# A change to a kernel

A Trainium2 kernel in raw Bass. Each change is traced through the code before it is run; then its result is given, and at the end why.

## The inputs

From the reference program:

~~~python
D_MODEL = 1024
BATCH = 1
SEQ = 256
DEPTH = 2
HEAD_DIM = 64
MIX_WIDTH = D_MODEL
MOBA_HEADS = 6
MLSTM_HEADS = 4
SWA_Q_HEADS = 6
SWA_KV_HEADS = 2
MOBA_WIDTH = MOBA_HEADS * HEAD_DIM
MLSTM_WIDTH = MLSTM_HEADS * HEAD_DIM
SWA_Q_WIDTH = SWA_Q_HEADS * HEAD_DIM
SWA_KV_WIDTH = SWA_KV_HEADS * HEAD_DIM
MOBA_BLOCK = 256
MOBA_TOPK = 3
MOBA_Q_CHUNK = 64
MLSTM_CHUNK = 64
CONV_WIDTH = 4
SWA_WINDOW = 128
ROPE_THETA = 10000.0
D_FF = 4 * D_MODEL
NORM_EPS = 1e-6
IN_SPLITS = (MOBA_WIDTH, MOBA_WIDTH, MOBA_WIDTH, SWA_Q_WIDTH, SWA_KV_WIDTH, SWA_KV_WIDTH, 2 * MLSTM_WIDTH, MLSTM_WIDTH, MLSTM_WIDTH, MLSTM_HEADS, MLSTM_HEADS)
IN_WIDTH = sum(IN_SPLITS)
GRID_W = 64
CTX_LEN = 256
N_Q_HEADS = 8
N_KV_HEADS = 2
GQA_GROUP = N_Q_HEADS // N_KV_HEADS
ATTN_WIDTH = N_Q_HEADS * HEAD_DIM
KV_WIDTH = N_KV_HEADS * HEAD_DIM
CONV_GROUPS = 4
CONV_WIDTH_2 = CONV_GROUPS * 64
CONV_K = 3
FOURIER_GROUPS = 4
FOURIER_GROUP_DIM = 64
N_BRANCHES = 3
D_FF_2 = 4 * D_MODEL
Q_BLOCK = 128
def setup_inputs(seed=0):
    out = dict(first_inputs(seed))
    for name, value in second_inputs(seed + 1).items():
        if name != "x":
            out[name + "_2"] = value
    return out
def setup_inputs(seed=0):
    import zlib
    import numpy as np
    out = dict(_drawn_inputs(seed))
    spreads = {}
    factors = {'conv_b': 4.109,
     'igate_b': 41.654,
     'mlstm_norm': 4.577,
     'moba_q_norm': 8.0,
     'moba_k_norm': 8.0,
     'swa_q_norm': 8.0,
     'swa_k_norm': 8.0,
     'swa_sinks': 3.645,
     'ctx_2': 8.0,
     'c_ctx_2': 3.045,
     'b_mod_2': 4.688,
     'g_norm1_2': 4.441,
     'g_norm2_2': 3.526,
     'g_q_2': 8.0,
     'g_k_2': 8.0}
    for name, (base, spread) in spreads.items():
        noise = np.random.default_rng([zlib.crc32(name.encode()), seed]).standard_normal(out[name].shape)
        drawn = base * np.exp(spread * noise) if base else spread * noise
        out[name] = __import__('jax').numpy.asarray(drawn.astype(out[name].dtype))
    for name, factor in factors.items():
        out[name] = (out[name] * factor).astype(out[name].dtype)
    return out
~~~

## The kernel

This version passes the check below. Parts that the changes do not touch are left out, as marked.

~~~python
from contextlib import ExitStack
from itertools import islice
import numpy as np
import concourse.bass as bass
from concourse import mybir
F32 = mybir.dt.float32
F32R = mybir.dt.float32r
ALU = mybir.AluOpType
ACT = mybir.ActivationFunctionType
AX_X = mybir.AxisListType.X
P = 128
D = 1024
KT = D // P
S = 256
# ... lines 15 to 35 left out
RAW_N, HL_N = 6, 4
# ... lines 37 to 109 left out
NTH = {c: i for i, c in enumerate(SPLITS)}
# ... lines 111 to 122 left out
K_BD = K_CL + 4 * S
K_W = K_BD + 256
def shape_constants():
# ... lines 126 to 137 left out
    ang = np.arange(S, dtype=np.float32)[:, None] * inv[None, :]
    inv2 = (np.float32(10000.0) ** (-np.arange(16, dtype=np.float32) / np.float32(16))).astype(np.float32)
    rows = np.repeat(np.arange(S // 64, dtype=np.float32)[:, None] * inv2, 64, axis=0)
    cols = np.tile(np.arange(64, dtype=np.float32)[:, None] * inv2, (S // 64, 1))
# ... lines 142 to 147 left out
    k = np.arange(S)
    w = 2 * np.pi * ((k[:, None] * k[None, :]) % S) / S
    for f, fn in enumerate((np.cos, np.sin)):
        v = (fn(w) / 16.0).astype(np.float32).reshape(NT, P, S)
        for n in range(NT):
            t[:, K_CL + f * 2 * S + n * S:K_CL + f * 2 * S + (n + 1) * S] = v[n]
# ... lines 154 to 159 left out
def build(nc, a, out):
    with ExitStack() as ctx:
        at = [16512]
        def sb(name, shape, dt=F32, where=None):
            size = 4 * int(np.prod(shape[1:]))
            offset = at[0] if where is None else where
            if where is None:
                at[0] += (size + 31) // 32 * 32
            return nc.alloc_sbuf_tensor_at(name, shape, dt, offset=offset)
        def sem(name):
            return ctx.enter_context(nc.semaphore(name))
        at_raw = at[0]
        RAW = sb("RAW", [P, RAW_N, CW])
        HI = sb("HI", [P, HL_N, CW], F32R)
        LO = sb("LO", [P, RAW_N, CW], F32R, at_raw)
        X = sb("X", [P, NT, D])
# ... lines 176 to 181 stand in the diff
        Z = sb("Z", [P, NT, ZW])
        QKT = sb("QKT", [P, NSL // 2, S])
        GN = sb("GN", [P, DEPTH, 4, DH])
        at[0] = at_z + 32768
        at_pm = at[0]
        PM = sb("PM", [P, 2, 512])
# ... lines 188 to 197 left out
        C32 = sb("C32", [P, KT, 32])
# ... lines 199 to 218 left out
        SCL = sb("SCL", [P, DEPTH, 2, KT, 2])
# ... lines 220 to 225 left out
        XP = sb("XP", [P, 4, S + 3])
        CV = sb("CV", [P, 4, S])
# ... lines 228 to 230 left out
        V65 = sb("V65", [P, NT, ML_H, DH + 1], F32, at_ah)
# ... lines 232 to 236 left out
        U2 = sb("U2", [P, 2, 512], F32, at_pm)
        RL = sb("RL", [P, 2, 512], F32, at_pt)
        DG = sb("DG", [P, NT, ML_H, P], F32, at_ptm)
        SG = sb("SG", [P, 4, S], F32, at_ptm)
        SO = sb("SO", [P, NT, ML_H * DH], F32, at_ptm)
        HIDH = sb("HIDH", [P, 2, 4, S], F32R, at_z)
        HIDL = sb("HIDL", [P, 2, 4, S], F32R, at_z + 8192)
# ... lines 244 to 246 left out
        A12 = sb("A12", [P, 2, 2, S], F32, at_yn)
        YT = sb("YT", [P, QH // 2, S], F32, at_yn + 4096)
        UB = sb("UB", [P, 3, 2, S], F32, at_pm)
# ... lines 250 to 257 left out
        QT2 = sb("QT2", [P, 4, S])
        KTB = sb("KTB", [P, 2, 2 * S])
# ... lines 260 to 262 left out
        CXP = sb("CXP", [P, 2, S + 2])
        YC = sb("YC", [P, 2, S])
        YF = sb("YF", [P, 2, S])
# ... lines 266 to 270 left out
        PS = ctx.enter_context(nc.psum_tensor("PS", [P, 8, 512], F32))
# ... lines 272 to 277 left out
        s_used = sem("chunk_used")
        s_gfree = sem("group_evacuated")
        s_ufree = sem("ubank_evacuated")
# ... lines 281 to 326 left out
        s_ms3 = sem("mlstm_scores")
        s_mp = sem("mlstm_probs")
        s_mt = sem("mlstm_transposed")
        s_mtc = sem("mlstm_transposed_copied")
        s_mo = sem("mlstm_output")
        s_h = sem("mlstm_h")
# ... lines 333 to 338 stand in the diff
        s_hl = sem("hidden_low")
        s_out = sem("result_written")
        s_ctx = sem("ctx_loaded")
        s_scl = sem("norm_scales")
        s_pad = sem("conv_pads")
        s_sq2 = sem("qk2_squares")
# ... lines 345 to 381 left out
        def mlp_chunks(up, down, l):
            for i in range(4):
                for j in (2 * i, 2 * i + 1):
                    for h in range(2):
                        yield tiled(up, l, 0, KT, 512 * j + 256 * h, 256), KT, 256
# ... lines 387 to 396 left out
        def chunks1(l):
            w = a["w_in"]
            yield from mod_chunks(LAYERS[l].m_in)
            yield tiled(w, l, 0, KT, C_GATE, 8), KT, 8
            for c in (C_LQK, C_LQK + 256):
                yield tiled(w, l, 0, KT, c, 256), KT, 256
            yield from halves(w, l, 0)
            for c in (512, C_LV + ML_H * DH):
                yield tiled(w, l, 0, KT, c, 256), KT, 256
            for c in (768, 1280):
                yield from halves(w, l, c)
            yield tiled(w, l, 0, KT, C_LV, 256), KT, 256
# ... lines 409 to 413 left out
        def chunk_words(c):
            return KT * 8 if c in NARROW else CW
        def chunks2(q):
            w, l = a["w_in_2"], q.layer
            if q.mini:
                yield tiled(w, l, 0, KT, B_K, 256), KT, 256
            yield from mod_chunks(q.m_in)
            for c in (0, 256, 512, B_F):
                yield tiled(w, l, 0, KT, c, 256), KT, 256
            yield from halves(w, l, B_Q)
            yield tiled(w, l, 0, KT, B_K, 256), KT, 256
# ... lines 425 to 433 left out
            for j in range(2):
                yield from halves(a["w_o_2"], l, 512 * j)
            chunks = mlp_chunks(a["w_ff1_2"], a["w_ff2_2"], l)
            yield next(chunks)
            yield from mod_chunks(q.m_mlp)
# ... lines 439 to 444 stand in the diff
            return norm_scale(e.q, 0, e.stream)
        def norm_scale(q, n, stream):
            return (lambda k: SCL[:, q.layer, n, k, stream:stream + 1],
                    lambda k: MOD[:, q.layer, M_SH[n] + k, stream:stream + 1])
        def pair_of(k):
# ... lines 450 to 454 left out
        def _(sp):
            sp.dma_start(X[:, :, :], a["x"][0].rearrange("(t p) d -> p t d", p=P)).then_inc(s_xin, 16)
            def load(c, src, kt, n):
                if c >= RAW_N:
                    sp.wait_ge(s_used, c - RAW_N + 1 + HL_N)
# ... lines 460 to 494 left out
        def _(pool):
# ... lines 496 to 507 left out
            nc.gpsimd.memset(CXP[:, :, S + 1:S + 2], 0.0).then_inc(s_pad, 1)
# ... lines 509 to 517 left out
        def _(act):
            def cast(dst, src):
                return nc.scalar.copy(dst, src)
            chain = [0]
            def link(ins):
                chain[0] += 1
                ins.then_inc(s_av, 1)
                act.wait_ge(s_av, chain[0])
# ... lines 526 to 540 left out
            def parameters():
                act.wait_ge(s_par, 1)
                cast(PAR[:, 0:120], PS[:, 6, 0:120])
                cast(PAR[:, 128:236], PS[:, 7, 0:108]).then_inc(s_parc, 1)
# ... lines 545 to 547 left out
            def split(c):
                act.wait_ge(s_raw[c % RAW_N], 16 * (c // RAW_N + 1))
                i = NTH[c]
                if i >= HL_N:
                    act.wait_ge(s_used, SPLITS[i - HL_N] + 1 + HL_N)
                n = chunk_words(c)
                cast(HI[:, i % HL_N, 0:n], RAW[:, c % RAW_N, 0:n]).then_inc(s_hi, 1)
# ... lines 555 to 569 left out
            def high(n, scale=None, shift=None, steps=range(4)):
                for s in steps:
                    act.wait_ge(s_tp, n + s - steps[0] + 1)
                    dst = AH[:, 2 * s:2 * s + 2, :].rearrange("p a n -> p (a n)")
                    if scale is None:
                        cast(dst, PS[:, 6 + s % 2, :]).then_inc(s_thi, 1)
# ... lines 576 to 585 left out
                    else:
                        link(last)
                        cast(dst, TMP[:, s % 2, :]).then_inc(s_thi, 1)
            def copy_group(pair, c, dst, n):
                act.wait_ge(s_used, c + 1 + HL_N)
                for t in range(NT):
                    last = cast(dst[:, t, :], PS[:, 2 * pair + t, 0:n])
# ... lines 593 to 596 left out
            def rows_out(m, banks):
                if m.here:
                    for j in range(m.groups):
                        act.wait_ge(s_used, m.at(2 * j + 1) + 1 + HL_N)
                        cast(ROWS[:, j, :], PS[:, banks[j], :]).then_inc(s_mrow, 1)
                    for j in range(2, m.n):
                        ahead(m.at(j))
            def mlp(q, c, u, late=NO_SLOT):
# ... lines 605 to 610 stand in the diff
                                act.wait_ge(s_ctx, 16)
                            sum_squares(CTX if e.stream else X)
                        if e and i == 3 and j == 5:
                            act.wait_ge(s_hl, 16 * q + 16)
                            act.wait_ge(s_scl, 2 * e.q.layer + 1)
                            high(e.t, *scaled_by(e), steps=(0, 1))
# ... lines 617 to 624 stand in the diff
                        if i == 0 and j == 0:
                            rows_out(late, (0,))
            for l in range(DEPTH):
                L = LAYERS[l]
                c0, g0, u0, t0, h0 = L.c_in, GR1 * l, UC1 * l, 3 * l, 12 * l
                if l == 0:
# ... lines 631 to 644 left out
                for k in range(9):
# ... lines 646 to 648 left out
                    if k in (1, 2):
                        act.wait_ge(s_used, c0 + k + 1 + HL_N)
                        j = k - 1
                        cast(XP[:, 2 * j:2 * j + 2, 3:3 + S],
                             PS[:, 4 + j, :].rearrange("p (a n) -> p a n", a=2)).then_inc(s_ufree, 1)
                    if k == 1:
                        act.wait_ge(s_ga, l + 1)
                        link(nc.scalar.activation(GT1[:, :, :], GT1[:, :, :], ACT.Exp))
# ... lines 657 to 677 left out
                def turned(j):
                    w = 512 if j < 5 else 256
                    act.wait_ge(s_qt, 6 * l + j + 1)
                    cast(QKT[:, 2 * j:2 * j + w // 256, :].rearrange("p a n -> p (a n)"),
                         PS[:, 6 + QT_BANK[j], 0:w]).then_inc(s_qtc, 1)
                def weights_turned(j):
                    act.wait_ge(s_mt, 3 * l + j + 1)
                    cast(PTM[:, j, :, :].rearrange("p a n -> p (a n)"), PS[:, 3, :]).then_inc(s_mtc, 1)
# ... lines 686 to 692 left out
                def heads_out(pair):
                    act.wait_ge(s_o, 6 * l + pair + 1 + 1)
                    col = 2 * DH * pair if pair < MOBA_H // 2 else 2 * DH * pair + DH * ML_H
                    for j in range(2):
                        last = cast(YN[:, :, col + DH * j:col + DH * j + DH],
                                    PS[:, 2, 128 * j:128 * j + 128].rearrange("p (t d) -> p t d", t=2))
                    last.then_inc(s_oe, 1)
                def rows_kept(j):
                    act.wait_ge(s_used, L.m_o.c + 2 * j + 2 + HL_N)
                    cast(ROWS4[:, j, :], PS[:, 3, :]).then_inc(s_mrow, 1)
# ... lines 703 to 719 left out
                cast(V65[:, :, :, DH:DH + 1], ONES[:, 0:NT * ML_H].rearrange("p (t h d) -> p t h d", t=NT, d=1))
                cast(V65[:, :, :, 0:DH],
# ... lines 722 to 725 left out
                cast(QK[:, :, NQK + 1, :], QK[:, :, NQK - 2, :]).then_inc(s_qsw, 1)
# ... lines 727 to 749 left out
                act.wait_ge(s_used, L.c_o + 2 + 1 + HL_N)
                high(4 * t0 + 8, gain, steps=(0, 1))
                ahead(L.c_o + 3)
                act.wait_ge(s_used, L.c_o + 3 + 1 + HL_N)
# ... lines 754 to 795 left out
            for q in PASSES:
# ... lines 797 to 812 left out
                def heads_out2(m):
                    act.wait_ge(s_o2, 8 * q.p + 2 * m + 2 + 1)
                    cast(YT[:, m, :], PS[:, 2, 0:S]).then_inc(s_oe2, 1)
# ... lines 816 to 829 left out
                if q.mini:
                    act.wait_ge(s_qk2, q.qk)
                    cast(QK2[:, :, 10, :], QK2[:, :, 9, :])
                    cast(QK2[:, :, 11, :], QK2[:, :, 8, :]).then_inc(s_qw2, 1)
                rows_out(q.m_in, q.mod_banks)
                qt0 = 3 * q.p + (1 if q.mini else 0)
                for k in range(19):
                    ahead(q.ck(k))
                    if MOD_K < k <= MOD_K + q.m_o.n and k % 2:
                        j = (k - MOD_K) // 2 - 1
                        act.wait_ge(s_used, q.m_o.at(2 * j + 1) + 1 + HL_N)
                        cast(ROWS[:, j % 2, :], PS[:, 3, :]).then_inc(s_mrow, 1)
                    if k == 18:
                        act.wait_ge(s_yc, q.p + 1)
                        act.wait_ge(s_fyc, q.p + 1)
                        act.wait_ge(s_used, q.ck(17) + 1 + HL_N)
                        cast(AH[:, 0:2, :], YC[:, :, :])
                        cast(AH[:, 2:4, :], YF[:, :, :]).then_inc(s_yh, 1)
                    if k == 0 and not q.mini:
                        act.wait_ge(s_gfree, q.g + 2)
                    if k < 3:
                        act.wait_ge(s_used, q.ck(k) + 1 + HL_N)
                        cast(UB[:, k, :, :].rearrange("p a n -> p (a n)"), PS[:, 4 + (q.u + k) % 2, :]).then_inc(s_ufree, 1)
# ... lines 853 to 868 left out
                    if k == 7:
                        act.wait_ge(s_fy, q.p + 1)
                        cast(YF[:, :, :].rearrange("p a n -> p (a n)"), PS[:, 6, :]).then_inc(s_fyc, 1)
                    if k == 10:
                        act.wait_ge(s_qk2, q.qk + 1)
                        cast(QK2[:, :, 10, :], QK2[:, :, 9, :])
                        cast(QK2[:, :, 11, :], QK2[:, :, 8, :]).then_inc(s_qw2, 1)
# ... lines 876 to 880 left out
                    if k >= 8 and k % 2 == 0:
                        j = k // 2 - 4
                        act.wait_ge(s_used, q.ck(k) + 1 + HL_N)
# ... lines 884 to 894 left out
                cast(AH[:, 4:8, :], YT[:, :, :]).then_inc(s_ath, 1)
# ... lines 896 to 920 left out
        def _(dve):
            chain = [0]
            def link(ins):
                chain[0] += 1
                ins.then_inc(s_dv, 1)
                dve.wait_ge(s_dv, chain[0])
            tt, ts, stt = nc.vector.tensor_tensor, nc.vector.tensor_scalar, nc.vector.scalar_tensor_tensor
            for s, n in ((s_used, HL_N), (s_gfree, 2), (s_ufree, 2), (s_tlo, 2), (s_qtc, 2), (s_sm, 2), (s_pt, 2), (s_pe, 2), (s_o, 1), (s_oe, 1),
                         (s_qc2, 2), (s_x2, 2), (s_t2, 2), (s_p2, 2), (s_o2, 1), (s_oe2, 1)):
                dve.sem_inc(s, n)
            def split(c):
                dve.wait_ge(s_hi, NTH[c] + 1)
                n = chunk_words(c)
                tt(LO[:, c % RAW_N, 0:n], RAW[:, c % RAW_N, 0:n], HI[:, NTH[c] % HL_N, 0:n].bitcast(F32),
# ... lines 935 to 938 left out
            def norm(n, m, src):
                dve.wait_ge(s_ss, n + 1)
                stt(MS[:, 0:2], SSQ[:, 0, :], EPS, SSQ[:, 1, :], ALU.add, ALU.add).then_inc(s_ms, 1)
                dve.wait_ge(s_rs, m + 1)
                for t in range(NT):
                    last = ts(YN[:, t, :], src[:, t, :], RS[:, t:t + 1], None, ALU.mult)
                last.then_inc(s_src, 1)
            def low(n, scale=None, shift=None, steps=range(4)):
                for s in steps:
                    d = 2 * s
                    hi = AH[:, d:d + 2, :].rearrange("p a n -> p (a n)").bitcast(F32)
                    lo = AL[:, d:d + 2, :].rearrange("p a n -> p (a n)")
                    dve.wait_ge(s_thi, n + s - steps[0] + 1)
                    full = PS[:, 6 + s % 2, :] if scale is None else TMP[:, s % 2, :]
                    if scale is not None and shift is not None and vector_scales(s, shift):
                        for j in range(2):
                            last = ts(TMP[:, s % 2, 256 * j:256 * j + 256], PS[:, 6 + s % 2, 256 * j:256 * j + 256],
                                      scale(d + j), shift(d + j), ALU.mult, ALU.add)
                        link(last)
                    if scale is not None and shift is None:
                        for j in range(2):
                            last = stt(lo[:, 256 * j:256 * j + 256], PS[:, 6 + s % 2, 256 * j:256 * j + 256],
                                       scale(d + j), hi[:, 256 * j:256 * j + 256], ALU.mult, ALU.subtract)
                        last.then_inc(s_tlo, 1)
                    else:
                        tt(lo, full, hi, ALU.subtract).then_inc(s_tlo, 1)
            def inverse_variance(n, m):
                dve.wait_ge(s_ss, n + 1)
                stt(MS[:, 0:2], SSQ[:, 0, :], EPS, SSQ[:, 1, :], ALU.add, ALU.add).then_inc(s_ms, 1)
                dve.wait_ge(s_rs, m + 1)
                tt(VAR[:, :], RS[:, 0:NT], RS[:, 0:NT], ALU.mult).then_inc(s_src, 1)
            def add_group(c, half, res=X, gate=None, g=None, var=None):
                dve.wait_ge(s_used, c + 1 + HL_N)
                cols = slice(512 * half, 512 * half + 512)
                src = [PS[:, 2 * half + t, :] for t in range(NT)]
                if gate is not None:
# ... lines 975 to 977 left out
                    link(last)
                    src = [TM[:, t, :] for t in range(NT)]
                for t in range(NT):
                    if var is None:
                        last = tt(res[:, t, cols], src[t], res[:, t, cols], ALU.add)
                    else:
                        last = stt(res[:, t, cols], src[t], var[:, t:t + 1], res[:, t, cols], ALU.mult, ALU.add)
# ... lines 985 to 989 left out
            def mod_column(g, bank):
                l, k = g // 12, 4 * (g % 12)
                tt(MOD[:, l, k:k + 4, :], PS[:, bank, 0:8].rearrange("p (c s) -> p c s", s=2),
                   PAR[:, 128 + 48 * l + k:132 + 48 * l + k].unsqueeze(2).to_broadcast((P, 4, 2)),
                   ALU.add).then_inc(s_modc, 1)
# ... lines 995 to 999 left out
            def norm_scales(l, n):
                dve.wait_ge(s_modc, 12 * l + 4 + 6 * n)
                g = PAR[:, 32 + 16 * n + 8 * l:40 + 16 * n + 8 * l].unsqueeze(2).to_broadcast((P, KT, 2))
                last = stt(SCL[:, l, n, :, :], MOD[:, l, M_SC[n]:M_SC[n] + 8, :], 1.0, g, ALU.add, ALU.mult)
                if n == 0:
                    last = ts(GQ2[:, l, 0, :], GQ2[:, l, 0, :], ISC, None, ALU.mult)
                last.then_inc(s_scl, 1)
                dve.wait_ge(s_scl, 2 * l + n + 1)
            def mlp(q, c, u, m, later=None):
# ... lines 1009 to 1014 stand in the diff
                        if e and i == 2 and j == 4:
                            if e.stream:
                                norm_scales(e.q.layer, 0)
                            norm(e.norm, e.pow, CTX if e.stream else X)
                        if e and i == 3 and j == 5:
                            low(e.t, *scaled_by(e), steps=(0, 1))
                        if e and i == 3 and j > 5:
                            low(e.t + j - 4, *scaled_by(e), steps=(j - 4,))
                        if j < 4:
# ... lines 1024 to 1032 stand in the diff
                        if i == 0 and j == 1:
                            mod_out(m, (0,))
            norm(0, 0, X)
            split(0)
            low(0, lambda k: PAR[:, k:k + 1])
            for c in range(1, SPLIT_LEAD):
                split(c)
            dve.wait_ge(s_row, 16 * N_ROWS)
            link(ts(NSK[:, :, :], SK[:, :, :], -1.0, None, ALU.mult))
            dve.wait_ge(s_cs, 1)
            link(nc.vector.memset(C32[:, :, :], 0.0))
            tt(C32[:, :, 0:2].rearrange("p k s -> p s k"), PAR[:, 64:80].rearrange("p (s k) -> p s k", s=2),
               SGC[:, :].rearrange("p (s k) -> p s k", s=2), ALU.mult).then_inc(s_c4, 1)
            for l in range(DEPTH):
                L = LAYERS[l]
# ... lines 1048 to 1059 left out
                def qk_squares(r):
                    q, z, n, _ = parts(r)
                    dve.wait_ge(s_sq, 2 * l + r + 1)
                    link(nc.vector.tensor_reduce(MS[:, 0:2 * n].rearrange("p (t h) -> p t h", t=NT), q, AX_X, ALU.add))
                    ts(MS[:, 0:2 * n], MS[:, 0:2 * n], 1.0 / DH, EPS, ALU.mult, ALU.add).then_inc(s_ms, 1)
                def qk_norm(r):
# ... lines 1066 to 1068 left out
                    link(tt(q, z, rs.to_broadcast((P, NT, n, DH)), ALU.mult))
# ... lines 1070 to 1073 left out
                    link(last)
                def qk_sin(r):
# ... lines 1076 to 1079 left out
                    link(tt(z[:, :, :, 32:64], q[:, :, :, 0:32], b, ALU.mult))
                def qk_cos(r):
# ... lines 1082 to 1084 left out
                    link(tt(q2, q2, cos.to_broadcast((P, NT, 2 * n, 32)), ALU.mult))
                    tt(q[:, :, :, 0:32], q[:, :, :, 0:32], z[:, :, :, 0:32], ALU.subtract)
                    tt(q[:, :, :, 32:64], q[:, :, :, 32:64], z[:, :, :, 32:64], ALU.add).then_inc(s_qk, 1)
                def convolve(*js):
                    wc = lambda j, q: PAR[:, 80 + 16 * l + 4 * j + q:81 + 16 * l + 4 * j + q]
                    for j in js:
                        for q in range(4):
                            if j == 0:
                                last = ts(CV[:, q, :], XP[:, q, 0:S], wc(0, q), PAR[:, 112 + 4 * l + q:113 + 4 * l + q],
                                          ALU.mult, ALU.add)
                            else:
                                last = stt(CV[:, q, :], XP[:, q, j:j + S], wc(j, q), CV[:, q, :], ALU.mult, ALU.add)
                        last.then_inc(s_cv, 1) if j == 3 else link(last)
                zero_m, caus = CT[:, K_M:K_M + 128], CT[:, K_M + 128:K_M + 256]
                f = G8[:, :, 4:8]
                for k in range(9):
                    ahead(c0 + k)
                    if k == 1:
                        dve.wait_ge(s_gfree, g0 + 3)
                        link(tt(G8[:, :, :], Z[:, :, Z_GATE:ZW], IFB[:, l:l + 1, :].to_broadcast((P, NT, 8)), ALU.add))
                        stt(GT1[:, :, :], f, -1.0, f, ALU.mult, ALU.min).then_inc(s_ga, 1)
                        mod_out(L.m_in, (2, 3))
                    if k == 2:
                        dve.wait_ge(s_gl, l + 1)
                        stt(GT2[:, :, :], f, 0.0, GT1[:, :, :], ALU.min, ALU.subtract).then_inc(s_lf, 1)
                    if k == 3:
                        dve.wait_ge(s_b, l + 1)
                        link(nc.vector.tensor_copy(BS[:, :, :], PS[:, 6, 0:8].rearrange("p (t h) -> p t h", t=NT)))
                        link(tt(ES[:, :, :], G8[:, :, 0:4], BS[:, :, :], ALU.subtract))
# ... lines 1114 to 1117 left out
                        dve.wait_ge(s_ufree, u0 + 2 + 2)
# ... lines 1119 to 1121 left out
                    if k == 5:
                        convolve(3)
                        dve.wait_ge(s_eb, l + 1)
                        for j in range(3):
                            m = (zero_m if j == 1 else caus).unsqueeze(1).to_broadcast((P, ML_H, P))
                            last = tt(ME[:, j, :, :], PS[:, 6 + j // 2, :].rearrange("p (h n) -> p h n", h=ML_H), m,
                                      ALU.add)
                        link(last)
                        link(nc.vector.tensor_reduce(RMX[:, :, :], ME[:, :, :, :], AX_X, ALU.max))
                    if k == 6:
                        link(tt(RMX[:, 1, :], RMX[:, 1, :], RMX[:, 2, :], ALU.max))
# ... lines 1133 to 1137 left out
                        tt(GT2[:, :, :], BS[:, :, :], RR[:, :, :], ALU.add).then_inc(s_mem, 1)
# ... lines 1139 to 1161 left out
                def maxima(pair):
                    for h in (2 * pair, 2 * pair + 1):
# ... lines 1164 to 1168 left out
                        nc.vector.tensor_tensor_reduce(PM[:, h % 2, 128:384], PS[:, 4 + h % 2, 128:384], old, 1.0, -3e38,
                                                       ALU.add, ALU.max, MX[:, h % 2, 1:2]).then_inc(s_sm, 1)
                        dve.wait_ge(s_sm, h0 + h + 1 + 2)
                        if h < MOBA_H:
                            ts(NB[:, h, :], MX[:, h % 2, :], -ISC, None, ALU.mult).then_inc(s_nb, 1)
# ... lines 1174 to 1214 left out
                ts(MS[:, 0:8], MS[:, 0:8], 1.0 / DH, EPS, ALU.mult, ALU.add).then_inc(s_ms, 1)
# ... lines 1216 to 1222 left out
                tt(SKE[:, :, :], NB[:, 6:12, :], SK[:, l, :].unsqueeze(2).to_broadcast((P, 6, 2)),
                   ALU.add).then_inc(s_ske, 1)
# ... lines 1225 to 1235 left out
                for j in range(4):
                    g = L.m_o.g + j
                    tt(MOD[:, g // 12, 4 * (g % 12):4 * (g % 12) + 4, :],
                       PS[:, 3, 8 * j:8 * j + 8].rearrange("p (c s) -> p c s", s=2),
                       PAR[:, 128 + 48 * (g // 12) + 4 * (g % 12):132 + 48 * (g // 12) + 4 * (g % 12)].unsqueeze(2)
                       .to_broadcast((P, 4, 2)), ALU.add).then_inc(s_modc, 1)
# ... lines 1242 to 1255 left out
            def head_squares(q, n, h1):
# ... lines 1257 to 1260 left out
                ts(MS[:, 0:w], MS[:, 0:w], 1.0 / DH, EPS, ALU.mult, ALU.add).then_inc(s_ms, 1)
            def head_norm(q, m, h1, signal):
# ... lines 1263 to 1272 left out
                last.then_inc(s_qk2, 1) if signal else link(last)
            def merge_step(q, t, n):
# ... lines 1275 to 1277 left out
                else:
                    dve.wait_ge(s_used, q.ck((19, 19, 20, 20, 21, 22)[n]) + 1 + HL_N)
# ... lines 1280 to 1282 left out
                stt(dst, ga, 1.0, PS[:, MERGE_BANK[q.step(t, n) % 4], :], ALU.add, ALU.mult).then_inc(s_mf, 1)
# ... lines 1284 to 1290 left out
            def output_step(q, t, half, R):
                if t == 0:
                    dve.wait_ge(s_bg, 10 * q.p + 8 + half + 1)
                else:
                    dve.wait_ge(s_used, q.c_o + 2 * half + 1 + 1 + HL_N)
# ... lines 1296 to 1299 left out
                tt(R[:, t, cols], TM[:, half, :], R[:, t, cols], ALU.add).then_inc(s_mx, 1)
            def merged_low(q, t):
                for b in range(2):
                    part = slice(4 * b, 4 * b + 4), slice(128 * t, 128 * t + 128)
                    dve.wait_ge(s_th, q.tile(0, t, b) + 1)
                    tt(AL[:, part[0], part[1]], PS[:, 6 + b, :].rearrange("p (a n) -> p a n", a=4),
                       AH[:, part[0], part[1]].bitcast(F32), ALU.subtract).then_inc(s_tl, 1)
            def normed_low(q, t, scale, shift):
# ... lines 1308 to 1312 left out
                for b in range(2):
                    part = slice(4 * b, 4 * b + 4), slice(128 * t, 128 * t + 128)
                    dve.wait_ge(s_th, q.tile(1, t, b) + 1)
                    tt(AL[:, part[0], part[1]], TMP[:, b, :].rearrange("p (a n) -> p a n", a=4),
                       AH[:, part[0], part[1]].bitcast(F32), ALU.subtract).then_inc(s_tl, 1)
            def tile_norm(q, t, R):
                dve.wait_ge(s_ms2, 2 * q.p + t + 1)
                stt(MS[:, t:t + 1], SSQ[:, 0, t:t + 1], EPS, SSQ[:, 1, t:t + 1], ALU.add, ALU.add).then_inc(s_ms, 1)
                dve.wait_ge(s_rs, q.pow + 2 + t + 1)
                ts(YN[:, t, :], R[:, t, :], RS[:, t:t + 1], None, ALU.mult).then_inc(s_nt, 1)
            for q in PASSES:
# ... lines 1324 to 1352 left out
                for k in range(19):
# ... lines 1354 to 1362 left out
                    if k == 18:
                        dve.wait_ge(s_yh, q.p + 1)
                        tt(AL[:, 0:2, :], YC[:, :, :], AH[:, 0:2, :].bitcast(F32), ALU.subtract)
                        tt(AL[:, 2:4, :], YF[:, :, :], AH[:, 2:4, :].bitcast(F32), ALU.subtract).then_inc(s_yl, 1)
                    if k == 3:
                        dve.wait_ge(s_ufree, q.u + 3 + 2)
# ... lines 1369 to 1383 left out
                    if k == 8 and q.stream == 0:
# ... lines 1385 to 1394 left out
                        tt(qk[:, :, :, 32:64], qk[:, :, :, 32:64], z[:, :, :, 32:64], ALU.add).then_inc(s_qk2, 1)
# ... lines 1396 to 1406 left out
                tt(AL[:, 4:8, :], YT[:, :, :], AH[:, 4:8, :].bitcast(F32), ALU.subtract).then_inc(s_atl, 1)
# ... lines 1408 to 1436 left out
        def _(pe):
# ... lines 1438 to 1442 left out
            def transposes(source, n, src, steps=range(4), m=NO_SLOT, banks=(4, 5), first=0, free=0):
# ... lines 1444 to 1449 left out
                for s in range(len(steps)):
# ... lines 1451 to 1453 left out
                    for k in range(2):
                        for t in range(NT):
                            col = 128 * (2 * (s + first) + k)
                            last = nc.tensor.transpose(PS[:, 6 + (s + first) % 2, 256 * k + 128 * t:256 * k + 128 * t + 128],
# ... lines 1458 to 1473 left out
            def arrived(c):
                pe.wait_ge(s_lo, NTH[c] + 1)
            def slot(c, kt, n):
                hi = HI[:, NTH[c] % HL_N, 0:kt * n].rearrange("p (a n) -> p a n", a=kt)
                lo = LO[:, c % RAW_N, 0:kt * n].rearrange("p (a n) -> p a n", a=kt)
                return hi, lo
            def tokens_out(c, bank, kt, n, ah, al, first, last, ts=None, tile=0, tiles=range(NT)):
                arrived(c)
                hi, lo = slot(c, kt, n)
                for t in tiles:
                    o = PS[:, bank + t, 0:n]
                    for j in range(kt):
                        if t == 0:
                            tile_split(ts, tile + j)
                        th, tl = ah[:, j, 128 * t:128 * t + 128], al[:, j, 128 * t:128 * t + 128]
                        mm(o, th, hi[:, j, :], start=first and j == 0, stop=False)
                        mm(o, th, lo[:, j, :], start=False, stop=False)
                        ins = mm(o, tl, hi[:, j, :], start=False, stop=last and j == kt - 1)
                if NT - 1 in tiles:
                    ins.then_inc(s_used, 1)
            def feature_part(c, bank, q, ks, ts=None):
                hi, lo = slot(c, KT, 256)
                o = PS[:, bank, 256 * q:256 * q + 256]
                for j in ks:
                    tile_split(ts, j)
                    wh, wl = hi[:, j, 128 * q:128 * q + 128], lo[:, j, 128 * q:128 * q + 128]
                    mm(o, wh, AH[:, j, :], start=j == 0, stop=False)
                    mm(o, wh, AL[:, j, :], start=False, stop=False)
                    ins = mm(o, wl, AH[:, j, :], start=False, stop=j == KT - 1)
                return ins
            def first_features(c, u, ts, free):
                for j in range(2):
                    pe.wait_ge(s_ufree, u + j + 1)
                    arrived(c + j)
                    feature_part(c + j, 4 + (u + j) % 2, 0, range(0, 4), ts if j == 0 else None)
                residual_turned(free, ts, (2, 3))
                for j in range(2):
                    feature_part(c + j, 4 + (u + j) % 2, 0, range(4, KT), ts if j == 0 else None)
                    feature_part(c + j, 4 + (u + j) % 2, 1, range(KT)).then_inc(s_used, 1)
            def features_out(c, bank, ah, al, ts=None, tiles=None, uses=1):
                arrived(c)
                hi, lo = slot(c, KT, 256)
                for q in range(2):
                    o = PS[:, bank, 256 * q:256 * q + 256]
                    for j in range(KT):
                        if q == 0:
                            tile_split(ts, j)
                        if tiles and q == 0 and j % 4 == 0:
                            pe.wait_ge(s_tl, tiles + j // 4 + 1)
                        wh, wl = hi[:, j, 128 * q:128 * q + 128], lo[:, j, 128 * q:128 * q + 128]
                        mm(o, wh, ah[:, j, :], start=j == 0, stop=False)
# ... lines 1525 to 1530 stand in the diff
                    half_group(c + h, g % 2, h, n)
            def half_tile(c, pair, h, t):
                arrived(c)
                hi, lo = slot(c, 4, 512)
                for j in range(4):
                    th, tl = (w[:, 4 * h + j, 128 * t:128 * t + 128] for w in (AH, AL))
                    o = PS[:, 2 * pair + t, :]
                    mm(o, th, hi[:, j, :], start=h == 0 and j == 0, stop=False)
                    mm(o, th, lo[:, j, :], start=False, stop=False)
                    last = mm(o, tl, hi[:, j, :], start=False, stop=h == 1 and j == 3)
                if t == NT - 1:
                    last.then_inc(s_used, 1)
            def half_group(c, pair, h, n=512, ts=None):
                tokens_out(c, 2 * pair, 4, n, AH[:, 4 * h:4 * h + 4, :], AL[:, 4 * h:4 * h + 4, :], h == 0, h == 1,
                           ts, 4 * h)
            def mod_chunk(m, j, banks, signal=True):
# ... lines 1547 to 1551 left out
                if signal:
                    last.then_inc(s_used, 1)
# ... lines 1554 to 1565 left out
                    pe.wait_ge(s_modc, m.g + m.groups)
            def mlp(q, c, u, m, ts, free=None, tiles=None):
                e = EARLY.get(q)
                if free:
                    first_features(c, u, ts, free)
                for i in range(4):
# ... lines 1572 to 1579 stand in the diff
                            mod_done(m)
                    if i == 0 and q >= DEPTH:
                        pe.wait_ge(s_gtc, 2 * (q - DEPTH) + 2)
                    for j in range(4):
                        b = j // 2
# ... lines 1585 to 1590 stand in the diff
                L = LAYERS[l]
                c0, g0, u0, t0, h0 = L.c_in, GR1 * l, UC1 * l, 3 * l, 12 * l
                pe.wait_ge(s_ufree, u0 + 2)
                pe.wait_ge(s_gfree, g0 + 2)
                ts = transposes(SRC1 * l, 4 * t0, YN, m=L.m_in, banks=(2, 3))
                tokens_out(c0, 0, KT, 8, AH, AL, True, True, ts)
                for j in range(2):
                    pe.wait_ge(s_ufree, u0 + j + 1)
                    features_out(c0 + 1 + j, 4 + j, AH, AL)
# ... lines 1600 to 1651 left out
                def modulation(j):
# ... lines 1653 to 1659 left out
                    last.then_inc(s_used, 1)
# ... lines 1661 to 1672 left out
                tokens_out(c0 + 5, 0, KT, 256, AH, AL, True, True)
                pe.wait_ge(s_gfree, g0 + 4)
                tokens_out(c0 + 6, 2, KT, 256, AH, AL, True, True)
# ... lines 1676 to 1679 left out
                pe.wait_ge(s_ufree, u0 + 2 + 2)
# ... lines 1681 to 1753 left out
                ts = 4 * t0 + 4
# ... lines 1755 to 1785 left out
            def merge_tile(q, t, n):
# ... lines 1787 to 1789 left out
                hi, lo = slot(c, kt, D if b < 2 else 512)
# ... lines 1791 to 1804 left out
                last.then_inc(s_used if t and n in (1, 3, 4, 5) else s_bg, 1)
            def output_tile(q, t, half, h):
                c = q.c_o + 2 * half + h
                arrived(c)
                hi, lo = slot(c, 4, 512)
# ... lines 1810 to 1820 left out
                if t:
                    last.then_inc(s_used, 1)
# ... lines 1823 to 1832 left out
            for q in PASSES:
# ... lines 1834 to 1866 left out
                ts = q.t
# ... lines 1868 to 1873 left out
                for k in range(3):
                    pe.wait_ge(s_ufree, q.u + k + 1)
# ... lines 1876 to 1897 left out
                for k in range(7, 19):
# ... lines 1899 to 1912 left out
                    if k == 10:
                        pe.wait_ge(s_qw2, q.qk + 1)
                        pe.wait_ge(s_fyc, q.p + 1)
                        pe.wait_ge(s_ufree, q.u + 3 + 2)
# ... lines 1917 to 1996 left out
~~~

## The check

Each version is built for the chip and then run in the instruction-level simulator with its race detector on. The run must end, and the outputs must be finite and agree with the reference within bounds. A version can fail by a data race, a semaphore race, a deadlock, NaN or inf, wrong values, a read of memory that it has not written, or a refusal by the build. The simulator fills memory that was never written with NaN and refuses most reads of bytes that still belong to an earlier tile.

## Change 1, to the kernel above

~~~diff
--- before.py
+++ after.py
@@ -176,6 +176,7 @@
         at_ah = at[0]
         AH = sb("AH", [P, KT, S], F32R)
         AL = sb("AL", [P, KT, S], F32R)
+        AHL = sb("AHL", [P, 2, KT, S], F32R, at_ah)
         at_yn = at[0]
         YN = sb("YN", [P, NT, D])
         at_z = at[0]
@@ -333,6 +334,7 @@
         s_hsq = sem("mlstm_h_squares")
         s_v65 = sem("mlstm_values")
         s_so = sem("output_gate")
+        s_up = sem("hidden_part_copied")
         s_rl = sem("hidden_relu")
         s_u2 = sem("hidden_square")
         s_hh = sem("hidden_high")
@@ -439,6 +441,12 @@
             yield from chunks
         LP = PASSES[-1]
         NCH = LP.end
+        def wide(i, j):
+            return i > 0 or j > 1
+        def copies(q, i, j):
+            return 14 * q + 4 * i + j - 1
+        def wide_banks(j):
+            return 4 if j % 2 else 6
         def vector_scales(s, shift):
             return shift is None or s % 2 == 1
         def scaled_by(e):
@@ -605,6 +613,11 @@
                 e = EARLY.get(q)
                 for i in range(4):
                     for j in range(8):
+                        if j < 4 and wide(i, j):
+                            b = wide_banks(j)
+                            act.wait_ge(s_used, c + 8 * i + j + late.n + 1 + HL_N)
+                            cast(U2[:, j % 2, :].rearrange("p (a n) -> p a n", a=2),
+                                 PS[:, b:b + 2, 0:256]).then_inc(s_up, 1)
                         ahead(c + 8 * i + j + late.n)
                         if e and i == 2 and j == 4:
                             if e.q.p == 0:
@@ -617,8 +630,13 @@
                         if e and i == 3 and j > 5:
                             high(e.t + j - 4, *scaled_by(e), steps=(j - 4,))
                         if j < 4:
-                            act.wait_ge(s_used, c + 8 * i + j + late.n + 1 + HL_N)
-                            nc.scalar.activation(RL[:, j % 2, :], PS[:, 4 + (u + j) % 2, :], ACT.Relu).then_inc(s_rl, 1)
+                            if wide(i, j):
+                                act.wait_ge(s_ufree, u + 4 * i + j + 1 + 2)
+                                up = U2[:, j % 2, :]
+                            else:
+                                act.wait_ge(s_used, c + 8 * i + j + late.n + 1 + HL_N)
+                                up = PS[:, 4 + (u + j) % 2, :]
+                            nc.scalar.activation(RL[:, j % 2, :], up, ACT.Relu).then_inc(s_rl, 1)
                             act.wait_ge(s_rl, 16 * q + 4 * i + j + 1)
                             nc.scalar.activation(HIDH[:, j // 2, 2 * (j % 2):2 * (j % 2) + 2, :].rearrange("p a n -> p (a n)"),
                                                  RL[:, j % 2, :], ACT.Square).then_inc(s_hh, 1)
@@ -1009,6 +1027,11 @@
                 e = EARLY.get(q)
                 for i in range(4):
                     for j in range(8):
+                        if j < 4 and wide(i, j):
+                            b = wide_banks(j)
+                            dve.wait_ge(s_up, copies(q, i, j))
+                            up = U2[:, j % 2, :].rearrange("p (a n) -> p a n", a=2)
+                            tt(up, up, PS[:, b:b + 2, 256:512], ALU.add).then_inc(s_ufree, 1)
                         ahead(c + 8 * i + j + m.n)
                         if later and i == 1 and j == 0:
                             inverse_variance(*later)
@@ -1024,9 +1047,12 @@
                             cols = 2 * (j % 2)
                             hid = HIDH[:, j // 2, cols:cols + 2, :].rearrange("p a n -> p (a n)")
                             dve.wait_ge(s_rl, 16 * q + 4 * i + j + 1)
-                            stt(U2[:, j % 2, :], PS[:, 4 + (u + j) % 2, :], 0.0, RL[:, j % 2, :], ALU.max,
-                                ALU.mult).then_inc(s_ufree, 1)
-                            dve.wait_ge(s_ufree, u + 4 * i + j + 1 + 2)
+                            if wide(i, j):
+                                link(stt(U2[:, j % 2, :], U2[:, j % 2, :], 0.0, RL[:, j % 2, :], ALU.max, ALU.mult))
+                            else:
+                                stt(U2[:, j % 2, :], PS[:, 4 + (u + j) % 2, :], 0.0, RL[:, j % 2, :], ALU.max,
+                                    ALU.mult).then_inc(s_ufree, 1)
+                                dve.wait_ge(s_ufree, u + 4 * i + j + 1 + 2)
                             dve.wait_ge(s_hh, 16 * q + 4 * i + j + 1)
                             tt(HIDL[:, j // 2, cols:cols + 2, :].rearrange("p a n -> p (a n)"),
                                U2[:, j % 2, :], hid.bitcast(F32), ALU.subtract).then_inc(s_hl, 1)
@@ -1525,6 +1551,16 @@
                         mm(o, wh, al[:, j, :], start=False, stop=False)
                         ins = mm(o, wl, ah[:, j, :], start=False, stop=j == KT - 1)
                 ins.then_inc(s_used, uses)
+            def features_wide(c, b):
+                arrived(c)
+                hi, lo = slot(c, KT, 256)
+                for q in range(2):
+                    for j in range(KT):
+                        wh, wl = hi[:, j, 128 * q:128 * q + 128], lo[:, j, 128 * q:128 * q + 128]
+                        mm(PS[:, b + q, :].rearrange("p (a n) -> p a n", a=2), wh, AHL[:, :, j, :],
+                           start=j == 0, stop=False)
+                        ins = mm(PS[:, b + q, 0:256], wl, AH[:, j, :], start=False, stop=j == KT - 1)
+                ins.then_inc(s_used, 1)
             def group(g, c, n=512):
                 pe.wait_ge(s_gfree, g + 1)
                 for h in range(2):
@@ -1572,8 +1608,11 @@
                     for j in range(2 if free and i == 0 else 0, 4):
                         pe.wait_ge(s_ufree, u + 4 * i + j + 1)
                         first = i == 0 and j == 0
-                        features_out(c + 8 * i + j + (0 if first else m.n), 4 + (u + j) % 2, AH, AL,
-                                     ts if first else None, tiles if first else None, 1 + m.n if first else 1)
+                        if wide(i, j):
+                            features_wide(c + 8 * i + j + m.n, wide_banks(j))
+                        else:
+                            features_out(c + 8 * i + j + (0 if first else m.n), 4 + (u + j) % 2, AH, AL,
+                                         ts if first else None, tiles if first else None, 1 + m.n if first else 1)
                         if i == 0 and j == 1:
                             mod_columns(m, (0,))
                         if i == 0 and j == 2:
@@ -1585,6 +1624,8 @@
                         pe.wait_ge(s_hl, 16 * q + 4 * i + 2 * b + 2)
                         tokens_out(c + 8 * i + 4 + j + m.n, 2 * (j % 2), 4, 512, HIDH[:, b, :, :],
                                    HIDL[:, b, :, :], i == 0 and b == 0, i == 3 and b == 1)
+                        if e and i == 3 and j == 0:
+                            pe.wait_ge(s_ufree, u + 4 * i + 2 + 1 + 2)
                         if e and i == 3 and j < 3:
                             transposes(e.src, e.t + j + (j > 0), YN, ((0, 1), (2,), (3,))[j], first=j + (j > 0))
             for l in range(DEPTH):
~~~

### Trace

**Step 1. The hunks in order.**
- `AHL`: an F32R view [P, 2, KT, S] at `at_ah`, over AH and AL.
- `s_up`: a new semaphore.
- `wide`, `copies`, `wide_banks`: steps other than (0,0) and (0,1) are wide; odd j uses banks 4,5 and even j uses banks 6,7.
- ACT mlp head: waits `s_used`, copies columns 0:256 of two banks into `U2[:, j % 2]`, increments `s_up`.
- ACT mlp body: the Relu of wide steps waits `s_ufree` and reads U2.
- DVE mlp head: waits `s_up`, adds columns 256:512 into U2, increments `s_ufree`.
- DVE mlp body: the wide `stt` works in place on U2, through `link`.
- PE `features_wide`: 512-column matmuls against AHL, then 256-column ones against AH.
- PE mlp: selects `features_wide`; before the early transposes it adds a wait on `s_ufree`.

**Step 2. Operands and layout.** AH is 8·256·4 = 8192 bytes per partition and AL follows directly, so `AHL[:, 0]` is AH and `AHL[:, 1]` is AL. The moving operand `AHL[:, :, j, :]` has 2·256 = 512 columns. The output is 512 fp32, exactly one 2 KiB bank. VectorE's add has one PSUM input and one SBUF input and writes SBUF. ScalarE reads PSUM and writes SBUF. These are legal, and no SBUF space is added.

**Step 3. Accumulation.** For each q, the j = 0 matmul starts bank b+q over all 512 columns. Then `wl` accumulates into 0:256, without start. Later trips add to both halves. The sum is wh·AH + wl·AH in the low half and wh·AL in the high half; DVE adds the two, which gives the old three terms. Columns 256:512 never get `stop=True`. The Trainium skill's PSUM page says the last-matmul flag has no observable effect on hardware, so the values stand there.

**Step 4. Counts.** `copies(q,0,2)` = 14q+1, `copies(q,0,3)` = 14q+2, `copies(q,1,0)` = 14q+3, `copies(q,3,3)` = 14q+14. There are 14 wide steps per mlp, so the next q continues at 14(q+1)+1. `s_ufree` still rises once per step, at `tt(up, up, ...)` on wide ones.

**Step 5. Can banks 4,5 be overwritten early?** Step (0,3) writes both. PE waits `s_ufree >= u + 4`; two of those are initial credits, so steps 0 and 1 are evacuated. Step (1,0) on banks 6,7 waits u+5, which covers (0,2). Step (1,1) waits u+6, which covers (0,3). The last, (3,3), waits u+16, covering (3,1). Banks 4,5 are safe.

**Step 6. Banks 6,7 against transposes.** Before (0,2) they held the turned tiles. Step 0's features wait for the splits through `tile_split` or `s_tl`, and AL is produced after those banks are read; the body of `tile_split` and part of `normed_low` are left out. At the end, the early transposes at i = 3, j = 0 had only `s_hl` 16q+14, covering steps (3,0) and (3,1). The new `pe.wait_ge(s_ufree, u + 4 * i + 2 + 1 + 2)` is u+17, reached by the add of (3,2). That add also follows ACT's copy through `s_up`, so both readers are finished.

**Step 7. Deadlock.** ACT's copy comes before `ahead` of its own step. It needs `s_used` of the current chunk. The first splits are `split(0)` and `range(1, SPLIT_LEAD)`, so splits run ahead of use; the current chunk does not hang on its own `ahead`. DVE's add needs only that copy. PE's u+17 wait needs `features_wide` of (3,2), already issued. No cycle appears.

**Step 8. U2 within one wide step.** DVE's add writes U2 and increments `s_ufree`. ACT waits u+4i+j+3, reads U2 in the Relu and increments `s_rl`. DVE's `stt` waits `s_rl`, so it is ordered after the add and after the Relu's read. `link` orders the subtraction after the `stt`. RL is rewritten only after the add of the same step, which is behind the `stt` of two steps before on DVE's strict FIFO queue.

**Step 9. U2 between steps: who frees slot j%2 for ACT's copy?** The previous user is step j−2, and its last access is the DVE subtraction `U2[:, j % 2, :], hid.bitcast(F32), ALU.subtract`, which increments `s_hl`. The copy waits only on `s_used` of its own chunk. For (1,0), ACT had just passed the wait for the add of (0,3). On DVE that add sits behind the subtraction of (0,2), so slot 0 is free. For (0,3), ACT had passed the wait for the add of (0,2), behind the subtraction of (0,1). These are closed by ACT's wait in the preceding wide step.

**Step 10. The first wide step, (0,2).** The preceding step (0,1) is not wide, so ACT runs its `else` branch and waits for `s_used` and `s_rl`, not for `s_ufree`. Slot 0 was used by step (0,0) on DVE in this order: `stt` writes U2[0] and increments `s_ufree` to u+3; DVE waits for it; DVE waits `s_hh` 16q+1; the subtraction reads U2[0].
ACT's copy into U2[0] needs `s_used` from `features_wide`. PE's wait there is `s_ufree >= u + 3`, met by the `stt` of step 0, before the subtraction. Nothing in that chain contains `s_hl` 16q+1 or any later DVE instruction.

**Step 11. Could another edge order it?**
- `arrived(c)` waits `s_lo`, a DVE split. It would help only if the chunk of step 2 were split after step 0's subtraction, thus at `ahead` of step 1. The loop `range(1, SPLIT_LEAD)` does something only for a lead of 2 or more, which puts that split at or before `ahead` of step 0. The constant and the body of `ahead` are left out.
- `mod_done`, with its `s_modc` wait, comes after the features of j = 2.
- `mod_columns` comes before them; its body is left out, and the matching DVE `mod_out` runs only after step 1.
- `rows_out` on ACT waits `s_used`, from PE.
- The old code had no such hazard: only DVE wrote U2 in the mlp.

The pair is an ACT write against a DVE read of U2[:, 0, :], unordered in the printed lines. The big overview page says the engines run in parallel and are ordered only by semaphores. In time the subtraction probably comes well before, so values are likely intact; the ordering is still absent.

**Step 12. Weighing.** Arithmetic, counts, bank reuse and deadlock hold. The one fault is met in the first mlp at i = 0, j = 2: the ScalarE copy into U2 slot 0 against the unfinished step-0 subtraction. A race detector that follows semaphore edges should report it. The remaining doubt lies in the hidden body of `ahead` and in `mod_columns`. The forecast is a data race.

Verdict before the run: it fails with a data race (chance of passing: 23 in 100).

### Result

The version read memory that it had not written, or went out of bounds.

~~~text
RuntimeError: Attempt to read data for sbuf tensor AHL_55 (id: 12) accessed memory that's potentially conflicting with
  - AH_53 (line 168, 
~~~

## Trying a fix

The message, cut after "line 168,", refuses a read through AHL_55 of bytes that the simulator still assigns to AH_53. Line 168 is the allocation inside `sb`. `AH` and `AL` are written under their own names by `high`, `low` and other casts; nothing printed writes `AHL`. Yet change 1 allocates `AHL` as a third tensor at `at_ah`, and `features_wide` reads it. The equal addresses in step 2 do not make it the same tensor. A repair must give writer and reader one tensor: allocate `AHL` once, and make `AH` and `AL` slices of it. That mends every writer at once. The race of steps 10 and 11 likely comes next, since `split` leads are hidden, so the copy into `U2` also waits on `s_hl` for the subtraction two steps back.

~~~diff
--- before.py
+++ after.py
@@ -175,7 +175,6 @@
         X = sb("X", [P, NT, D])
         at_ah = at[0]
-        AH = sb("AH", [P, KT, S], F32R)
-        AL = sb("AL", [P, KT, S], F32R)
-        AHL = sb("AHL", [P, 2, KT, S], F32R, at_ah)
+        AHL = sb("AHL", [P, 2, KT, S], F32R)
+        AH, AL = AHL[:, 0, :, :], AHL[:, 1, :, :]
         at_yn = at[0]
         YN = sb("YN", [P, NT, D])
@@ -617,4 +616,5 @@
                             b = wide_banks(j)
                             act.wait_ge(s_used, c + 8 * i + j + late.n + 1 + HL_N)
+                            act.wait_ge(s_hl, 16 * q + 4 * i + j - 1)
                             cast(U2[:, j % 2, :].rearrange("p (a n) -> p a n", a=2),
                                  PS[:, b:b + 2, 0:256]).then_inc(s_up, 1)
~~~

All reads and writes of `AH`, `AL` and `AHL` now name one tensor of 16384 bytes, at the old addresses, so the total is unchanged. For step (0,2) the new wait is 16q+1, the subtraction of step (0,0); it needs only earlier ScalarE work, so it closes no cycle. The remaining risks are a left-out use that needs `AH` as a tensor rather than a slice, and hidden users of banks 6 and 7. A pass is more likely than not. Chance of passing: 77 in 100.

The patched version passed the check.

The run confirms that one tensor behind the three names ends the refused read; the patched version was not run on a chip. The slices end that fault at unchanged addresses and keep the wide steps. They give the matmuls the same bytes as before, so on this fault they satisfy only the checker's ownership rule; of the two hunks, only the `s_hl` wait changes what a chip would do. No run tested the `s_hl` wait alone, and its race rests on a guess at hidden split leads. Past (0,2) it adds order that step 9 found already present. The subtraction needs more than "only earlier ScalarE work": it also follows VectorE's own queue.

## Why change 1 failed

The check refuses most reads of bytes that still belong to another tensor, as it refused this one, and equal addresses do not change the owner. Before the change the printed matmuls read `AH` and `AL` under the names that their writers used. AH takes 8·256·4 = 8192 bytes and AL follows, so by that arithmetic a chip would read the intended bytes; on this fault only the checker objects (not run).

The trace in hindsight. Step 2 went wrong. It used the fact that "`AHL[:, 0]` is AH and `AHL[:, 1]` is AL" to accept the operand and never asked who writes under the name `AHL`. The check states the ownership rule, so the failure was visible before the run. Step 12 carries the error on: it calls the U2 pair "the one fault" and forecasts a data race.

Steps 10 and 11 found a different, later hazard: ACT's copy into U2 slot 0 at (0,2) has no printed edge from the step-0 subtraction. Whether the detector would have reported it is not known: the ownership error ended the first run, and the patched version already had the wait.

Step 9 closes its two cases by VectorE's queue order. The patched version's wait counts the subtraction itself, 16q+3 for (1,0) and 16q+2 for (0,3).

To carry over. When a change adds a second allocated tensor over live bytes, find a write under the new name to the bytes it reads, after the last write under the old name and before that read; matching addresses do not satisfy this simulator, while views of a single allocation do.
